# A change to a kernel

A Trainium2 kernel in Tile for eight cores. Each change is traced through the code before it is run; then its result is given, and at the end why.

## The inputs

From the reference program:

~~~python
D_MODEL = 1024
BATCH = 1
SEQ = 2048
DEPTH = 1
N_ATTN_HEADS = 4
ATTN_HEAD_DIM = 64
ATTN_V_DIM = 2 * ATTN_HEAD_DIM
ATTN_WIDTH = N_ATTN_HEADS * ATTN_V_DIM
LRU_WIDTH = D_MODEL - ATTN_WIDTH
LRU_BLOCKS = 8
LRU_BLOCK_DIM = LRU_WIDTH // LRU_BLOCKS
LRU_CONV_WIDTH = 4
LRU_CONV_LEFT = 2
LRU_C = 8.0
N_DIRECTIONS = 2
IN_WIDTH = 3 * ATTN_WIDTH + 2 * LRU_WIDTH
D_FF = 2816
FFN_CONV_WIDTH = 3
FFN_CONV_LEFT = (FFN_CONV_WIDTH - 1) // 2
Q_BLOCK = 128
NORM_EPS = 1e-6
kernel_name = "hymba_diffattn_rglru_convglu_encoder"
_drawn_inputs = setup_float32
def setup_float32(seed: int = 0) -> dict:
    key = jax.random.key(0)
    ks = jax.random.split(key, 24)
    f32 = jnp.float32
    def nrm(k, shape, scale):
        return jax.random.normal(k, shape, f32) * scale
    a0 = jax.random.uniform(ks[12], (DEPTH, N_DIRECTIONS, LRU_WIDTH), f32, 0.9, 0.999)
    s0 = a0 ** (1.0 / LRU_C)
    lru_lambda = jnp.log(s0) - jnp.log1p(-s0)
    return {
        "x": jax.random.normal(ks[0], (BATCH, SEQ, D_MODEL), f32),
        "attn_norm_g": 1.0 + nrm(ks[1], (DEPTH, D_MODEL), 0.02),
        "w_in": nrm(ks[2], (DEPTH, D_MODEL, IN_WIDTH), D_MODEL ** -0.5),
        "lambda_q1": nrm(ks[3], (DEPTH, ATTN_HEAD_DIM), 0.1),
        "lambda_k1": nrm(ks[4], (DEPTH, ATTN_HEAD_DIM), 0.1),
        "lambda_q2": nrm(ks[5], (DEPTH, ATTN_HEAD_DIM), 0.1),
        "lambda_k2": nrm(ks[6], (DEPTH, ATTN_HEAD_DIM), 0.1),
        "subln_g": 1.0 + nrm(ks[7], (DEPTH, ATTN_V_DIM), 0.02),
        "lru_conv_w": nrm(ks[8], (DEPTH, LRU_CONV_WIDTH, LRU_WIDTH), LRU_CONV_WIDTH ** -0.5),
        "lru_conv_b": nrm(ks[9], (DEPTH, LRU_WIDTH), 0.02),
        "lru_w_a": nrm(ks[10], (DEPTH, N_DIRECTIONS, LRU_BLOCKS, LRU_BLOCK_DIM, LRU_BLOCK_DIM), LRU_BLOCK_DIM ** -0.5),
        "lru_b_a": nrm(ks[11], (DEPTH, N_DIRECTIONS, LRU_WIDTH), 0.1),
        "lru_w_x": nrm(ks[13], (DEPTH, N_DIRECTIONS, LRU_BLOCKS, LRU_BLOCK_DIM, LRU_BLOCK_DIM), LRU_BLOCK_DIM ** -0.5),
        "lru_b_x": nrm(ks[14], (DEPTH, N_DIRECTIONS, LRU_WIDTH), 0.1),
        "lru_lambda": lru_lambda,
        "w_out": nrm(ks[15], (DEPTH, D_MODEL, D_MODEL), D_MODEL ** -0.5),
        "ffn_norm_g": 1.0 + nrm(ks[16], (DEPTH, D_MODEL), 0.02),
        "w_up": nrm(ks[17], (DEPTH, D_MODEL, 2 * D_FF), D_MODEL ** -0.5),
        "ffn_conv_w": nrm(ks[18], (DEPTH, FFN_CONV_WIDTH, 2 * D_FF), FFN_CONV_WIDTH ** -0.5),
        "ffn_conv_b": nrm(ks[19], (DEPTH, 2 * D_FF), 0.02),
        "w_down": nrm(ks[20], (DEPTH, D_FF, D_MODEL), D_FF ** -0.5),
        "final_norm_g": 1.0 + nrm(ks[21], (D_MODEL,), 0.02),
    }
def setup_float32(seed=0):
    import zlib
    import numpy as np
    out = dict(_drawn_inputs(seed))
    spreads = {}
    factors = {'lambda_q1': 3.932,
     'lambda_k1': 2.854,
     'lambda_q2': 8.0,
     'subln_g': 5.196,
     'lru_b_a': 5.804,
     'lru_b_x': 4.545,
     'ffn_norm_g': 4.282,
     'ffn_conv_b': 4.373,
     'final_norm_g': 2.746}
    for name, (base, spread) in spreads.items():
        noise = np.random.default_rng([zlib.crc32(name.encode()), seed]).standard_normal(out[name].shape)
        drawn = base * np.exp(spread * noise) if base else spread * noise
        out[name] = __import__('jax').numpy.asarray(drawn.astype(out[name].dtype))
    for name, factor in factors.items():
        out[name] = (out[name] * factor).astype(out[name].dtype)
    return out
def setup_inputs():
    return {k: jnp.asarray(v).astype(jnp.bfloat16) for k, v in setup_float32(0).items()}
~~~

## The kernel

This version passes the check below.

~~~python
import numpy as np
import ml_dtypes
import concourse.bass as bass
import concourse.tile as tile
from concourse.kernels.custom_comms.operand import get_peer_info
from concourse.libnrt import ArmIdentity
from concourse import mybir
BF = mybir.dt.bfloat16
F32 = mybir.dt.float32
AF = mybir.ActivationFunctionType
ALU = mybir.AluOpType
AX = mybir.AxisListType
GROUPS = [list(range(8))]
EPS = 1e-6
D = 1024
S = 2048
DFF = 2816
KB = 1024
def input_shard_spec():
    ch = ("core_a", "core_b", "hbm")
    return {
        "x": (None, ch, None),
        "lru_conv_w": (None, None, ch),
        "lru_conv_b": (None, ch),
        "lru_w_a": (None, None, ch, None, None),
        "lru_b_a": (None, None, ch),
        "lru_w_x": (None, None, ch, None, None),
        "lru_b_x": (None, None, ch),
        "lru_lambda": (None, None, ch),
    }
def _tables():
    bf = ml_dtypes.bfloat16
    t = np.arange(S)
    hi, lo = (t // 128) * 128.0, (t % 128) * 1.0
    one, zero = np.ones(S), np.zeros(S)
    aug = np.zeros((8, 3, 5, S), np.float32)
    corr = np.zeros((8, 128, 128), np.float32)
    sc = np.zeros((8, 4), np.float32)
    j = np.arange(128)[:, None]
    i = np.arange(128)[None, :]
    for r in range(8):
        c = 8.0 * 2.0 ** (-2 * (r // 2 + 1))
        aug[r, 0] = np.stack([-c * hi, -c * lo, one, one, zero])
        aug[r, 1] = -aug[r, 0]
        aug[r, 1, 2:4] = -1.0
        aug[r, 2] = np.stack([one, one, c * hi, c * lo, one])
        corr[r] = -2.0 * c * np.maximum(j - i, 0)
        sc[r] = [1.0 - r % 2, -(r % 2), 0.0 if r == 0 else 1.0, 0.0 if r == 7 else 1.0]
    return aug.astype(bf), corr.astype(bf), sc
def kernel(tc, ins, outs):
    nc = tc.nc
    with tc.tile_pool(name="sb", bufs=1) as sb, tc.tile_pool(
        name="ps", bufs=1, space=bass.MemoryType.PSUM
    ) as ps:
        ET = mybir.EngineType
        with tc.manual_schedule(engines={ET.PE, ET.Activation, ET.DVE, ET.Pool, ET.SP}):
            _body(tc, nc, ins, outs, sb, ps)
def _body(tc, nc, ins, outs, sb, ps):
    pe, act, dve, pool, sp = nc.tensor, nc.scalar, nc.vector, nc.gpsimd, nc.sync
    cnt = [0]
    def T(shape, dt, off, name):
        cnt[0] += 1
        n = f"{name}_{cnt[0]}"
        return sb.tile(shape, dt, offset=off, name=n, tag=n)
    def P(shape, bank, name, dt=F32):
        cnt[0] += 1
        n = f"{name}_{cnt[0]}"
        return ps.tile(shape, dt, offset=bank * 2048, name=n, tag=n)
    cur = [0]
    def C(shape, dt, name):
        size = int(np.prod(shape[1:])) * (2 if dt == BF else 4)
        size = (size + 31) // 32 * 32
        t = T(shape, dt, cur[0], name)
        cur[0] += size
        return t
    pid = nc.partition_id()
    aug_np, corr_np, sc_np = _tables()
    id_d = nc.inline_tensor(np.eye(128).astype(ml_dtypes.bfloat16), name="id_tab")
    aug_d = nc.inline_tensor(aug_np, name="aug_tab")
    sc_d = nc.inline_tensor(sc_np, name="sc_tab")
    ct_d = nc.inline_tensor(corr_np, name="corr_tab")
    halo_d = nc.dram_tensor("halo_rows", [8, 2, D], BF)
    ident_t = C([128, 128], BF, "ident")
    corr_t = C([128, 128], BF, "corr")
    ident, corr = ident_t[:], corr_t[:]
    ident2t = C([128, 64], BF, "ident2t")
    eps = C([128, 2], F32, "eps")
    sct = C([128, 4], F32, "sct")
    gatt = C([128, 8], BF, "gatt")
    gatt32 = C([128, 8], F32, "gatt32")
    gffn = C([128, 8], BF, "gffn")
    gffn32 = C([128, 8], F32, "gffn32")
    gsub = C([128, 1], BF, "gsub")
    gsub32 = C([128, 1], F32, "gsub32")
    gfin = C([128, D], BF, "gfin")
    cwr = C([44, 4, 128], BF, "cwr")
    cw32 = C([128, 4, 44], F32, "cw32")
    lpar = C([128, 8], BF, "lpar")
    lpar32 = C([128, 8], F32, "lpar32")
    kk = C([128, 6], F32, "kk")
    wga = C([128, 2, 64], BF, "wga")
    wgx = C([128, 2, 64], BF, "wgx")
    dg = C([128, 4, 128], BF, "dg")
    lq = C([128, 4, 64], BF, "lq")
    lp = C([128, 2, 64], F32, "lp")
    ls = C([128, 4], F32, "ls")
    fac = C([128, 1], F32, "fac")
    ssq = C([128, 4], F32, "ssq")
    mhalf = C([128, 4], F32, "mhalf")
    half = C([128, 1], F32, "half")
    rs = C([128, 16], F32, "rs")
    rso = C([128, 8], F32, "rso")
    fss = C([128, 8], F32, "fss")
    hcol = C([128, 8, 2], BF, "hcol")
    O_WOUT = 9 * KB
    assert cur[0] <= O_WOUT, cur[0]
    O_WUP = O_WOUT + 16 * KB
    O_WDN = O_WUP + 88 * KB
    O_R = O_WDN + 44 * KB
    cur[0] = O_R
    rQ = C([128, 8, 512], BF, "rQ")
    QR = C([128, 8, 256], BF, "QR")
    V = C([128, 16, 129], BF, "V")
    O_PT = cur[0]
    cur[0] += 6 * KB
    oS = [C([128, 8, 128], BF, "oS") for _ in range(2)]
    cS = [C([128, 8, 128], BF, "cS") for _ in range(2)]
    yr = C([128, 4, 256], BF, "yr")
    O_YSD = cur[0]
    ysd = C([64, 8, 256], BF, "ysd")
    xm = C([128, 2, D], BF, "xm")
    O_X2 = cur[0]
    x2 = C([128, 2, D], F32, "x2")
    O_TMP = cur[0]
    rG = T([64, 8, 256], BF, O_X2, "rG")
    win = T([128, 8, 2560], BF, O_WUP, "win")
    o = O_WUP + 44 * KB
    hT = T([128, 8, 256], BF, o, "hT")
    xs = T([128, 2, D], BF, o + 4 * KB, "xs")
    junk = T([128, 2, D], BF, o + 8 * KB, "junk")
    sV = T([128, 8, 2, 129], BF, o + 12 * KB, "sV")
    o = O_WUP + 66 * KB
    sX = T([64, 8, 256], BF, o, "sX")
    sG = T([64, 8, 256], BF, o + 4 * KB, "sG")
    sQ = T([64, 8, 512], BF, o + 8 * KB, "sQ")
    x = ins["x"]
    w_in = ins["w_in"]
    act.dma_start(out=lpar[:, 7:8], in_=ins["lru_lambda"].rearrange("o d c -> (d c) o"))
    act.dma_start(out=ident, in_=id_d[:, :])
    for t in range(2):
        sp.dma_start(out=xm[:, t, :], in_=x[0, t * 128 : (t + 1) * 128, :])
    sp.dma_start(out=gatt[:], in_=ins["attn_norm_g"][0, :].rearrange("(k p) -> p k", p=128))
    def load_win(c0, n):
        sp.dma_start(
            out=win[:, :, c0 : c0 + n], in_=w_in[0, :, c0 : c0 + n].rearrange("(k p) c -> p k c", p=128)
        )
    for c0 in (1536, 1792, 2048, 2304):
        load_win(c0, 256)
    for c0 in (0, 512):
        load_win(c0, 256)
    for i, nm in enumerate(("lambda_q1", "lambda_k1", "lambda_q2", "lambda_k2")):
        sp.dma_start(out=lq[:, i, :], in_=ins[nm][:, :].to_broadcast([128, 64]))
    pool.dma_start(out=lpar[0:64, 0:4], in_=ins["lru_conv_w"][0].rearrange("t c -> c t"))
    for d in range(2):
        pool.dma_start(out=lpar[64 * d : 64 * d + 64, 4:5], in_=ins["lru_conv_b"].rearrange("o c -> c o"))
    pool.dma_start(out=lpar[:, 5:6], in_=ins["lru_b_a"].rearrange("o d c -> (d c) o"))
    pool.dma_start(out=lpar[:, 6:7], in_=ins["lru_b_x"].rearrange("o d c -> (d c) o"))
    pool.dma_start(out=wga[0:64], in_=ins["lru_w_a"][0, :, 0].rearrange("d i j -> i d j"))
    pool.dma_start(out=wgx[0:64], in_=ins["lru_w_x"][0, :, 0].rearrange("d i j -> i d j"))
    warm = T([128, 512], BF, O_PT, "warm")
    dve.memset(warm[:], 0.0)
    dve.memset(eps[:, 0:1], EPS)
    dve.memset(mhalf[:], -0.5)
    dve.memset(half[:], 0.5)
    xr = T([128, S + 4], BF, O_WDN, "xr")
    dve.memset(xr[64:128, :], 0.0)
    pw = P([128, 512], 7, "pwarm")
    def warmup(n):
        for _ in range(n):
            pe.matmul(pw[:], warm[:, 0:128], warm[:], start=True, stop=True)
    warmup(16)
    def rstd(ap, eps=EPS):
        if eps:
            pool.tensor_scalar(ap, ap, eps, None, ALU.add)
        pool.tensor_tensor(ap, ap, mhalf[:, 0 : ap.shape[1]], ALU.pow)
    act.activation(junk[:, 0, :], xm[:, 0, :], AF.Square, scale=D**-0.5, accum_out=ssq[:, 0:1])
    dve.tensor_tensor_reduce(
        junk[:, 1, :], xm[:, 1, :], xm[:, 1, :], 1.0 / D, EPS, ALU.mult, ALU.add, ssq[:, 1:2]
    )
    dve.tensor_copy(gatt32[:], gatt[:])
    dve.tensor_copy(kk[:, 0:1], lpar[:, 7:8])
    act.activation(kk[:, 1:2], kk[:, 0:1], AF.Abs)
    act.activation(kk[:, 1:2], kk[:, 1:2], AF.Exp, scale=-1.0)
    act.activation(kk[:, 1:2], kk[:, 1:2], AF.Ln, bias=1.0)
    rstd(ssq[:, 0:1])
    rstd(ssq[:, 1:2], 0.0)
    for t in range(2):
        dve.tensor_scalar(xs[:, t, :], xm[:, t, :], ssq[:, t : t + 1], None, ALU.mult)
    for t in range(2):
        tp = [P([128, 4, 128], 2 * t + e, "tp", BF) for e in range(2)]
        for e in range(2):
            for k in range(4):
                pe.transpose(tp[e][:, k, :], xs[:, t, (4 * e + k) * 128 : (4 * e + k + 1) * 128], ident)
        for k in range(4):
            for e in range(2):
                dst, g = hT[:, 4 * e + k, t * 128 : (t + 1) * 128], gatt32[:, 4 * e + k : 4 * e + k + 1]
                if e:
                    act.activation(dst, tp[e][:, k, :], AF.Copy, scale=g)
                else:
                    dve.tensor_scalar(dst, tp[e][:, k, :], g, None, ALU.mult)
    warmup(6)
    for t_ in (wga, wgx, dg):
        dve.memset(t_[64:128], 0.0)
    dve.memset(xr[0:64, 0:2], 0.0)
    dve.memset(xr[0:64, S + 2 : S + 4], 0.0)
    dve.memset(sV[:, :, :, 128:129], 1.0)
    dve.tensor_scalar(kk[:, 2:3], kk[:, 0:1], -1.0, 0.0, ALU.mult, ALU.max)
    dve.tensor_tensor(kk[:, 3:4], kk[:, 1:2], kk[:, 2:3], ALU.add)
    dve.tensor_scalar(kk[:, 4:5], kk[:, 3:4], -4.0, None, ALU.mult)
    dve.tensor_scalar(kk[:, 5:6], kk[:, 3:4], 4.0, None, ALU.mult)
    kneg, kpos = kk[:, 4:5], kk[:, 5:6]
    nbk = [0]
    def proj(c0, name):
        nbk[0] += 1
        pg = P([128, 256], 4 + nbk[0] % 4, name)
        for k in range(8):
            pe.matmul(pg[:], win[:, k, c0 : c0 + 128], hT[:, k, :], start=k == 0, stop=k == 7)
        return pg
    def proj_qk(m):
        pg = proj(128 * m, "pq")
        for e in range(2):
            dve.tensor_copy(sQ[:, 2 * m + e, 0:256], pg[64 * e : 64 * e + 64, :])
        pg = proj(512 + 128 * m, "pk")
        for e in range(2):
            act.copy(sQ[:, 2 * m + e, 256:512], pg[64 * e : 64 * e + 64, :])
    def proj_v(t):
        nbk[0] += 1
        pv = P([128, 4, 128], 6 + t, "pv")
        for k in range(8):
            pe.matmul(
                pv[:], hT[:, k, t * 128 : (t + 1) * 128], win[:, k, 1024:1536], start=k == 0, stop=k == 7
            )
        for c in range(2):
            dve.tensor_copy(sV[:, c::2, t, 0:128], pv[:])
    def alltoall(dst, src, pattern="R p S c -> S p R c", **kw):
        with tc.collective(replica_groups=GROUPS, shared_outs=[dst], sems=1) as cc:
            (recv,) = cc.sems
            cc.remote_dma_broadcast_einops(dst, src, remote_sem=recv, rearrange=pattern, **kw)
            cc.wait_inc(recv, 16, acquire=[dst])
    xcb = T([128, S], BF, O_WDN + 5 * KB, "xcb")
    th_r = T([128, S], F32, O_WDN + 9 * KB, "th_r")
    th_i = T([128, S], BF, O_WDN + 17 * KB, "th_i")
    aa = T([128, S], F32, O_WDN + 21 * KB, "aa")
    tau = T([128, S], BF, O_WDN + 29 * KB, "tau")
    uu = T([128, S], BF, O_WDN + 33 * KB, "uu")
    hh = T([128, S], BF, O_WDN + 9 * KB, "hh")
    def conv(c):
        px = P([128, 512], c, "px")
        for t in range(4):
            pe.matmul(px[:], dg[:, t, :], xr[:, c * 512 + t : c * 512 + t + 512], start=t == 0, stop=t == 3)
        dve.tensor_scalar(xcb[:, c * 512 : c * 512 + 512], px[:], lpar32[:, 4:5], None, ALU.add)
    def gates(c):
        cs = slice(c * 512, (c + 1) * 512)
        for w, i, dst in ((wga, 5, th_r), (wgx, 6, th_i)):
            pr = P([128, 512], i - 3, "pr")
            pe.matmul(pr[:], w[:].rearrange("i d j -> i (d j)"), xcb[:, cs], start=True, stop=True)
            act.activation(dst[:, cs], pr[:], AF.Tanh, bias=lpar32[:, i : i + 1], scale=0.5)
        act.activation(aa[:, cs], th_r[:, cs], AF.Exp, bias=kneg, scale=kneg)
        act.activation(tau[:, cs], th_r[:, cs], AF.Tanh, bias=kpos, scale=kpos)
        dve.scalar_tensor_tensor(th_i[:, cs], th_i[:, cs], 1.0, xcb[:, cs], ALU.add, ALU.mult)
        dve.scalar_tensor_tensor(uu[:, cs], aa[:, cs], 0.25, aa[:, cs], ALU.mult, ALU.mult)
        dve.scalar_tensor_tensor(tau[:, cs], uu[:, cs], 0.25, tau[:, cs], ALU.add, ALU.mult)
    def lru_sqrt(c):
        cs = slice(c * 512, (c + 1) * 512)
        act.activation(tau[:, cs], tau[:, cs], AF.Sqrt)
    def lru_u(c):
        cs = slice(c * 512, (c + 1) * 512)
        dve.tensor_tensor(uu[:, cs], tau[:, cs], th_i[:, cs], ALU.mult)
    for m in range(4):
        pg = proj(1536 + 128 * m, "pxr")
        dve.tensor_copy(sX[:, 2 * m, :], pg[0:64, :])
        act.copy(sX[:, 2 * m + 1, :], pg[64:128, :])
    alltoall(xr[0:64, 2 : S + 2].rearrange("p (R c) -> p R c", R=8), sX[:])
    for c0 in (256, 768):
        pool.tensor_copy(win[0:1, 0, c0 : c0 + 1], xr[0:1, 2:3])
        load_win(c0, 256)
    for m in range(4):
        pg = proj(2048 + 128 * m, "pgr")
        for e in range(2):
            act.activation(sG[:, 2 * m + e, :], pg[64 * e : 64 * e + 64, :], AF.Gelu_apprx_tanh)
        if m == 1:
            dve.tensor_copy(lpar32[:, 4:8], lpar[:, 4:8])
            dve.tensor_copy(lpar32[0:64, 0:4], lpar[0:64, 0:4])
            dve.tensor_scalar(lpar32[:, 5:7], lpar32[:, 5:7], 0.5, None, ALU.mult)
            for h in range(2):
                hs = slice(64 * h, 64 * h + 64)
                dve.tensor_copy(ident2t[hs, :], ident[hs, hs])
                for t in range(4):
                    dve.tensor_scalar(
                        dg[0:64, t, hs], ident[0:64, 0:64], lpar32[0:64, t : t + 1], None, ALU.mult
                    )
    alltoall(rG[:], sG[:])
    for c0 in (1024, 1280):
        pool.tensor_copy(win[0:1, 0, c0 : c0 + 1], rG[0:1, 0, 0:1])
        load_win(c0, 256)
    pool.memset(rQ[64:128], 0.0)
    pool.memset(QR[64:128], 0.0)
    pool.dma_start(out=corr, in_=ct_d[bass.ds(pid, 1), :, :].rearrange("o p f -> p (o f)"))
    pool.dma_start(out=sct[:], in_=sc_d[bass.ds(pid, 1), :].to_broadcast([128, 4]))
    for t_, i in ((rQ[64:69, :, 0:256], 0), (QR[64:69, :, :], 1), (rQ[64:69, :, 256:512], 2)):
        pool.dma_start(
            out=t_, in_=aug_d[bass.ds(pid, 1), i, :, :].rearrange("o r (R t) -> (o r) R t", R=8)
        )
    conv(0)
    conv(1)
    proj_qk(0)
    gates(0)
    conv(2)
    conv(3)
    proj_qk(1)
    gates(1)
    proj_qk(2)
    gates(2)
    proj_qk(3)
    alltoall(rQ[0:64], sQ[:])
    gates(3)
    dve.tensor_tensor(lp[:], lq[:, 0:4:2, :], lq[:, 1:4:2, :], ALU.mult)
    dve.tensor_reduce(ls[:, 0:2], lp[:], AX.X, ALU.add)
    act.activation(ls[:, 2:4], ls[:, 0:2], AF.Exp)
    for c in range(4):
        lru_sqrt(c)
    proj_v(0)
    dve.tensor_copy(QR[0:64, :, :], rQ[0:64, :, 0:256])
    proj_v(1)
    alltoall(V[:].rearrange("p (R t) c -> p R (t c)", R=8), sV[:].rearrange("p S t c -> p S (t c)"))
    for c in range(4):
        lru_u(c)
    dve.tensor_tensor(ls[:, 0:1], ls[:, 2:3], ls[:, 3:4], ALU.subtract)
    dve.tensor_scalar(ls[:, 1:2], ls[:, 0:1], 0.2, None, ALU.add)
    dve.scalar_tensor_tensor(fac[:], ls[:, 1:2], sct[:, 1:2], sct[:, 0:1], ALU.mult, ALU.add)
    sp.dma_start(out=gffn[:], in_=ins["ffn_norm_g"][0, :].rearrange("(k p) -> p k", p=128))
    sp.dma_start(out=gsub[:], in_=ins["subln_g"].rearrange("o p -> p o"))
    for t in range(3):
        sp.dma_start(out=cwr[:, t, :], in_=ins["ffn_conv_w"][0, t, :].rearrange("(k p) -> k p", p=128))
    sp.dma_start(out=cwr[:, 3, :], in_=ins["ffn_conv_b"][0, :].rearrange("(k p) -> k p", p=128))
    sp.dma_start(out=gfin[:], in_=ins["final_norm_g"].rearrange("(o n) -> o n", o=1).to_broadcast([128, D]))
    wout = T([128, 8, D], BF, O_WOUT, "wout")
    w_out = ins["w_out"]
    pool.tensor_copy(wout[0:1, 0, 0:1], V[0:1, 0, 0:1])
    for f in range(4):
        sp.dma_start(out=wout[:, f, :], in_=w_out[0, 128 * f : 128 * f + 128, :])
    for r in range(8):
        sp.dma_start(
            out=wout[16 * r : 16 * r + 16, 4:8, :],
            in_=w_out[0, 512 + 64 * r : 576 + 64 * r, :].rearrange("(f p) n -> p f n", p=16),
        )
    wup = [T([128, 2, 2 * DFF], BF, O_WUP + 22 * KB * q, "wup") for q in range(4)]
    wdn = [T([128, D], BF, O_WDN + 2 * KB * f, "wdn") for f in range(22)]
    def load_wup(i, after):
        k, h = i // 2, i % 2
        dst = wup[k // 2][:, k % 2, h * DFF : (h + 1) * DFF]
        pool.tensor_copy(dst[0:1, 0:1], after)
        sp.dma_start(out=dst, in_=ins["w_up"][0, k * 128 : k * 128 + 128, h * DFF : (h + 1) * DFF])
    def load_wdn(f, after):
        dst = wdn[f][:]
        pool.tensor_copy(dst[0:1, 0:1], after)
        sp.dma_start(out=dst, in_=ins["w_down"][0, f * 128 : f * 128 + 128, :])
    steps = [(par, hf, jp) for par in range(2) for hf in range(2) for jp in range(8)]
    pts, pos = {}, {}
    def scores(g):
        par, hf, jp = steps[g]
        blocks = [par + 2 * (4 * hf + b) for b in range(4)]
        ts = slice(par * 128, par * 128 + 128)
        qv = [rQ[:, 4 * hf : 4 * hf + 4, ts], QR[:, 4 * hf : 4 * hf + 4, ts]]
        s = P([128, 2, 512], 4 * (1 - g % 2), "s")
        for jj in range(2):
            j = 2 * jp + jj
            kt = rQ[:, jp, 256 + jj * 128 : 384 + jj * 128]
            nr = sum(1 for b in blocks if b < j)
            dia = j in blocks
            if nr:
                pe.matmul(
                    s[:, jj, 0 : nr * 128], kt, qv[1][:, 0:nr, :], start=True, stop=True, skip_group_check=True
                )
            if nr < 4:
                pe.matmul(
                    s[:, jj, nr * 128 : 512], kt, qv[0][:, nr:4, :], start=True, stop=not dia,
                    skip_group_check=True,
                )
            if dia:
                pe.matmul(
                    s[:, jj, nr * 128 : nr * 128 + 128], ident, corr, start=False, stop=True,
                    skip_group_check=True,
                )
        pt = T([128, 2, 512], BF, O_PT + 2 * KB * (g % 3), "pt")
        act.activation(pt[:], s[:], AF.Exp, scale=0.125)
        pts[g] = pt
    def pv(g):
        par, hf, jp = steps[g]
        if jp == 0:
            pos[g // 8] = [P([128, 2, 129], 6 + b, "po") for b in range(2)]
        po = pos[g // 8]
        for b2 in range(2):
            for jj in range(2):
                j = 2 * jp + jj
                for e in range(2):
                    b = 2 * b2 + e
                    pe.matmul(
                        po[b2][:, e, :], pts[g][:, jj, b * 128 : (b + 1) * 128], V[:, j, :],
                        start=j == 0 and e == 0, stop=j == 15, skip_group_check=True,
                    )
        if jp == 7:
            g0 = (g // 8) * 4
            for b in range(2):
                r2 = rs[:, g0 + 2 * b : g0 + 2 * b + 2]
                dve.reciprocal(r2, po[b][:, :, 128:129])
                dve.tensor_scalar(r2, r2, fac[:, 0:1], None, ALU.mult)
                for e in range(2):
                    c = 2 * b + e
                    dve.tensor_scalar(
                        oS[par][:, 4 * hf + c, :], po[b][:, e, 0:128], rs[:, g0 + c : g0 + c + 1], None, ALU.mult
                    )
    def attn(g0, g1, fill):
        for g in range(g0, g1):
            if g + 1 < 32:
                scores(g + 1)
            if g % 2 == 0:
                load_wup(g // 2, pts[g][0:1, 0, 0:1])
            pv(g)
            for fn in fill.get(g, ()):
                fn()
    def lru_scan():
        dve.tensor_tensor_scan(hh[0:64, :], aa[0:64, :], uu[0:64, :], 0.0, ALU.mult, ALU.add)
        dve.tensor_tensor_scan(
            hh[64:128, ::-1], aa[64:128, ::-1], uu[64:128, ::-1], 0.0, ALU.mult, ALU.add
        )
    def lru_out(c):
        py = P([64, 2, 256], 2 + c % 2, "py")
        pe.matmul(py[:], ident2t[:], hh[:, c * 512 : (c + 1) * 512], start=True, stop=True)
        dve.tensor_tensor(
            ysd[:, 2 * c : 2 * c + 2, :], py[:], rG[:, 2 * c : 2 * c + 2, :], ALU.mult
        )
    def lru_send():
        alltoall(yr[:], ysd[:], "R (f p) S c -> S (R p) f c", sizes=dict(f=4))
    hf1 = T([128, 8, 128], BF, O_TMP, "hf1")
    hf2 = T([128, 8, 134], BF, O_YSD, "hf2")
    class Mix:
        def __init__(self, t):
            ob = O_WDN + 22 * KB + 7 * KB * t
            self.t = t
            self.od = T([128, 4, 128], BF, ob, "od")
            self.osq = T([128, 4, 128], BF, ob + KB, "osq")
            self.onT = T([128, 4, 128], BF, ob + 2 * KB, "onT")
            self.hs = T([128, D], BF, ob + 3 * KB, "hs")
            self.xq = T([128, D], BF, ob + 5 * KB, "xq")
        def a(self):
            t, od = self.t, self.od
            dve.tensor_tensor(od[:], cS[t][:, 0:8:2, :], cS[t][:, 1:8:2, :], ALU.add)
            self.ro = rso[:, 4 * t : 4 * t + 4]
            for h in range(4):
                if t == 0:
                    dve.tensor_tensor_reduce(
                        self.osq[:, h, :], od[:, h, :], od[:, h, :], 1.0 / 128, EPS, ALU.mult, ALU.add,
                        self.ro[:, h : h + 1],
                    )
                else:
                    act.activation(
                        self.osq[:, h, :], od[:, h, :], AF.Square, scale=128**-0.5, accum_out=self.ro[:, h : h + 1]
                    )
            rstd(self.ro, EPS * t)
        def b(self):
            od = self.od
            for h in range(4):
                dve.tensor_scalar(od[:, h, :], od[:, h, :], self.ro[:, h : h + 1], None, ALU.mult)
        def b2(self):
            od = self.od
            tq = P([128, 4, 128], 2, "tq", BF)
            for h in range(4):
                pe.transpose(tq[:, h, :], od[:, h, :], ident)
            if self.t == 0:
                dve.tensor_scalar(self.onT[:], tq[:], gsub32[:, 0:1], None, ALU.mult)
            else:
                act.activation(self.onT[:], tq[:], AF.Copy, scale=gsub32[:, 0:1])
        def c(self, i):
            t = self.t
            if i == 0:
                self.px2 = [P([128, 512], 2 + h, "px2") for h in range(2)]
            ts = slice(t * 128, (t + 1) * 128)
            h = i // 2
            for f in range(4 * (i % 2), 4 * (i % 2) + 4):
                lhs = yr[:, f, ts] if f < 4 else self.onT[:, f - 4, :]
                pe.matmul(
                    self.px2[h][:], lhs, wout[:, (f + 4) % 8, h * 512 : (h + 1) * 512], start=f == 0, stop=f == 7
                )
            if i % 2:
                hsl = slice(h * 512, (h + 1) * 512)
                dve.tensor_tensor(x2[:, t, hsl], self.px2[h][:], xm[:, t, hsl], ALU.add)
        def d(self):
            t = self.t
            self.ss = fss[:, t : t + 1]
            if t == 0:
                dve.tensor_tensor_reduce(
                    self.xq[:], x2[:, t, :], x2[:, t, :], 1.0 / D, EPS, ALU.mult, ALU.add, self.ss
                )
            else:
                act.activation(self.xq[:], x2[:, t, :], AF.Square, scale=D**-0.5, accum_out=self.ss)
            rstd(self.ss, EPS * t)
        def e(self):
            t, hs = self.t, self.hs
            if t == 0:
                dve.tensor_scalar(hs[:], x2[:, t, :], self.ss, None, ALU.mult)
            else:
                act.activation(hs[:], x2[:, t, :], AF.Copy, scale=self.ss)
        def f(self):
            tp = P([128, 8, 128], 2, "tpn", BF)
            for k in range(8):
                pe.transpose(tp[:, k, :], self.hs[:, k * 128 : (k + 1) * 128], ident)
            for k in range(8):
                g = gffn32[:, k : k + 1]
                if self.t == 0:
                    dve.tensor_scalar(hf1[:, k, :], tp[:, k, :], g, None, ALU.mult)
                elif k % 2:
                    dve.tensor_scalar(hf2[:, k, 5:133], tp[:, k, :], g, None, ALU.mult)
                else:
                    act.activation(hf2[:, k, 5:133], tp[:, k, :], AF.Copy, scale=g)
    def ffn_params():
        pc = P([128, 4, 44], 3, "pc", BF)
        for i in range(4):
            pe.transpose(pc[:, i, :], cwr[:, i, :], ident[0:44, 0:44])
        dve.tensor_copy(cw32[:], pc[:])
        dve.tensor_copy(gffn32[:], gffn[:])
        dve.tensor_scalar(gsub32[:], gsub[:], 0.8, None, ALU.mult)
    scores(0)
    fill = {0: [lru_scan], 8: [lambda: lru_out(0), lambda: lru_out(1)], 9: [lambda: lru_out(2), lambda: lru_out(3)],
            10: [lru_send], 12: [ffn_params]}
    attn(0, 16, fill)
    alltoall(cS[0][:], oS[0][:])
    m0, m1 = Mix(0), Mix(1)
    attn(16, 32, {18: [m0.a], 19: [m0.b], 20: [m0.b2], 22: [lambda: m0.c(0)], 23: [lambda: m0.c(1)], 24: [lambda: m0.c(2)],
                  25: [lambda: m0.c(3)], 26: [m0.d], 28: [m0.e], 29: [m0.f]})
    alltoall(cS[1][:], oS[1][:])
    gt1 = T([128, 22, 128], BF, O_R, "gt1")
    gt2 = T([128, 22, 132], BF, O_R + 6 * KB, "gt2")
    nfb = [0]
    def up(hsrc, n, gt, g0, fill):
        m = n - 2
        prev = None
        def finish(f, ac, gl):
            act.activation(gl[:, 0:m], ac[:, 0, 0:m], AF.Gelu_apprx_tanh)
            pool.tensor_tensor(gt[:, f, g0 : g0 + m], gl[:, 0:m], ac[:, 1, 0:m], ALU.mult)
        for f in range(22):
            nfb[0] += 1
            i = nfb[0]
            pu = P([128, 2, n], (0, 1, 4, 5)[i % 4], "pu")
            ac = T([128, 2, 132], F32, O_R + 12 * KB + 1056 * (i % 6), "ac")
            gl = T([128, 132], BF, O_R + 12 * KB + 6336 + 288 * (i % 6), "gl")
            fis = (f, f + 22)
            for half, fi in enumerate(fis):
                for k in range(8):
                    pe.matmul(
                        pu[:, half, :], wup[k // 2][:, k % 2, fi * 128 : (fi + 1) * 128], hsrc[:, k, :],
                        start=k == 0, stop=k == 7,
                    )
            for half, fi in enumerate(fis):
                act.activation(
                    ac[:, half, 0:m], pu[:, half, 1 : m + 1], AF.Identity,
                    bias=cw32[:, 3, fi : fi + 1], scale=cw32[:, 1, fi : fi + 1],
                )
            for tap in (0, 2):
                for half, fi in enumerate(fis):
                    dve.scalar_tensor_tensor(
                        ac[:, half, 0:m], pu[:, half, tap : tap + m], cw32[:, tap, fi : fi + 1], ac[:, half, 0:m],
                        ALU.mult, ALU.add,
                    )
            if prev:
                finish(*prev)
            prev = (f, ac, gl)
            for fn in fill.get(f, ()):
                fn()
        finish(*prev)
    def halo():
        with tc.collective(replica_groups=GROUPS, shared_outs=[halo_d[:, :, :]], sems=2) as cc:
            for i, src in enumerate((m0.hs[0:1, :], m1.hs[127:128, :])):
                cc.remote_dma_broadcast_einops(
                    halo_d[:, i, :], src, remote_sem=cc.sems[i], repeat="R p c -> S (R p) c"
                )
                cc.wait_inc(cc.sems[i], 16, acquire=[halo_d[:, i, :]])
        with nc.allow_non_contiguous_dma(reason="halo"):
            for i, off in ((0, 7), (1, 1)):
                sp.dma_start(
                    out=hcol[:, :, i],
                    in_=halo_d[bass.ds((pid + off) % 8, 1), 1 - i, :].rearrange("o (k p) -> p (o k)", p=128),
                )
    def halo_in():
        for i, col in ((0, 0), (1, 133)):
            dve.scalar_tensor_tensor(
                hf2[:, :, col], hcol[:, :, i], sct[:, 2 + i : 3 + i], gffn32[:], ALU.mult, ALU.mult
            )
        dve.tensor_copy(hf2[:, :, 1:3], hf1[:, :, 0:2])
        dve.tensor_copy(hf2[:, :, 3:5], hf1[:, :, 126:128])
    def wd(f0, f1):
        def run():
            for f in range(f0, f1):
                load_wdn(f, hf2[0:1, 0, 133:134] if f >= 11 else cS[1][0:1, 0, 0:1])
        return run
    up(hf1, 128, gt1, 1, {2: [m1.a], 4: [m1.b], 6: [m1.b2, wd(0, 3)], 7: [lambda: m1.c(0), wd(3, 6)], 8: [lambda: m1.c(1)],
                          9: [lambda: m1.c(2)], 10: [lambda: m1.c(3)], 11: [m1.d, wd(6, 11)], 13: [m1.e, halo], 15: [m1.f],
                          20: [halo_in, wd(11, 22)]})
    up(hf2, 134, gt2, 0, {})
    pool.tensor_copy(gt1[:, :, 0:128:127], gt2[:, :, 0:4:3])
    by_logical = {}
    for k in range(128):
        a = ArmIdentity(k, n=128)
        by_logical[a.logical] = a.pa
    def route(logical):
        info = get_peer_info(by_logical[logical], by_logical[logical - logical % 8])
        return info.peer_pid, info.peer_routing_id, info.peer_dma_mask
    ev = [T([128, 8, D], BF, O_WUP + 20 * KB + 16 * KB * t, "ev") for t in range(2)]
    with tc.collective(replica_groups=GROUPS, shared_outs=[ev[0][:], ev[1][:]], sems=2) as cc:
        cc.wait_entry_barrier(synchronizes=[])
        for t in (1, 0):
            gsrc = gt2[:, :, 4:132] if t else gt1
            pd = [P([128, 512], (6 if t else 2) + h, "pd") for h in range(2)]
            xo = T([128, D], F32, O_WUP + 4 * KB * t, "xo")
            jk = T([128, D], BF, O_WUP + 8 * KB + 2 * KB * t, "jk")
            fin = T([128, D], BF, O_WUP + 12 * KB + 2 * KB * t, "fin")
            xg = T([128, D], F32, O_WUP + 52 * KB + 4 * KB * t, "xg")
            fs = fss[:, 2 + 3 * t : 5 + 3 * t]
            for h in range(2):
                hsl = slice(h * 512, (h + 1) * 512)
                for f in range(22):
                    pe.matmul(
                        pd[h][:], gsrc[:, f, :], wdn[f][:, hsl], start=f == 0, stop=f == 21
                    )
                dve.tensor_tensor(xo[:, hsl], pd[h][:], x2[:, t, hsl], ALU.add)
                act.activation(jk[:, hsl], xo[:, hsl], AF.Square, scale=D**-0.5, accum_out=fs[:, h : h + 1])
                if h == 0:
                    pool.tensor_scalar(fs[:, 2:3], fs[:, 0:1], EPS, None, ALU.add)
                dve.tensor_tensor(xg[:, hsl], xo[:, hsl], gfin[:, hsl], ALU.mult)
            pool.tensor_tensor(fs[:, 2:3], fs[:, 2:3], fs[:, 1:2], ALU.add)
            rstd(fs[:, 2:3], 0.0)
            act.activation(fin[:, 512:D], xg[:, 512:D], AF.Copy, scale=fs[:, 2:3])
            dve.tensor_scalar(fin[:, 0:512], xg[:, 0:512], fs[:, 2:3], None, ALU.mult)
            rows = outs[0][0].rearrange("(r t p) n -> t p r n", r=8, t=2)[t]
            for arm in tc.SwitchCoreId([mybir.EngineType.Pool, mybir.EngineType.SP], n=128):
                r = arm.logical % 8
                if r:
                    to, chip, mask = route(arm.logical)
                    cc.remote_dma(
                        ev[t][:, r, :], fin[:], remote_sem=cc.sems[t], pid=to, routing_id=chip, dma_engine_mask=mask
                    )
                else:
                    sp.dma_start(out=rows[:, 0, :], in_=fin[:])
                    got = sum(route(arm.logical + q)[2].bit_count() for q in range(1, 8))
                    cc.wait_inc(cc.sems[t], got, acquire=[ev[t][:, 1:8, :]])
                    sp.dma_start(out=rows[:, 1:8, :], in_=ev[t][:, 1:8, :])
~~~

## The check

Each version is built for the chip and then run in the instruction-level simulator with its race detector on. The run must end, and the outputs must be finite and agree with the reference within bounds. A version can fail by a data race, a semaphore race, a deadlock, NaN or inf, wrong values, a read of memory that it has not written, or a refusal by the build. The simulator fills memory that was never written with NaN and refuses most reads of bytes that still belong to an earlier tile. Tile gives a tile its slot at its first write; tiles of one tag take their slots in the order in which the code first writes them, while other ready work may be reordered; a deadlock over slots is found when the kernel is built.

## Change 1, to the kernel above

~~~diff
--- before.py
+++ after.py
@@ -79,6 +79,7 @@
     aug_d = nc.inline_tensor(aug_np, name="aug_tab")
     sc_d = nc.inline_tensor(sc_np, name="sc_tab")
     ct_d = nc.inline_tensor(corr_np, name="corr_tab")
+    rowmax_d = nc.dram_tensor("rowmax", [16, 128], BF)
     halo_d = nc.dram_tensor("halo_rows", [8, 2, D], BF)
     ident_t = C([128, 128], BF, "ident")
     corr_t = C([128, 128], BF, "corr")
@@ -111,6 +112,14 @@
     rs = C([128, 16], F32, "rs")
     rso = C([128, 8], F32, "rso")
     fss = C([128, 8], F32, "fss")
+    ones2 = C([128, 2], BF, "ones2")
+    nmx = C([128, 2], BF, "nmx")
+    gd = C([1, 4], F32, "gd")
+    flag = C([1, 1], mybir.dt.int32, "flag")
+    mx = C([128, 16, 4], F32, "mx")
+    mxb = C([128, 16], F32, "mxb")
+    nmax = C([128, 16], BF, "nmax")
+    nmaxT = C([16, 128], BF, "nmaxT")
     hcol = C([128, 8, 2], BF, "hcol")
     O_WOUT = 9 * KB
     assert cur[0] <= O_WOUT, cur[0]
@@ -124,6 +133,7 @@
     O_PT = cur[0]
     cur[0] += 6 * KB
     oS = [C([128, 8, 128], BF, "oS") for _ in range(2)]
+    O_CS = cur[0]
     cS = [C([128, 8, 128], BF, "cS") for _ in range(2)]
     yr = C([128, 4, 256], BF, "yr")
     O_YSD = cur[0]
@@ -174,6 +184,9 @@
     dve.memset(half[:], 0.5)
     xr = T([128, S + 4], BF, O_WDN, "xr")
     dve.memset(xr[64:128, :], 0.0)
+    dve.memset(ones2[:], 0.0)
+    dve.memset(ones2[0:64, 0:1], 1.0)
+    dve.memset(ones2[64:128, 1:2], 1.0)
     pw = P([128, 512], 7, "pwarm")
     def warmup(n):
         for _ in range(n):
@@ -333,6 +346,10 @@
     dve.tensor_copy(QR[0:64, :, :], rQ[0:64, :, 0:256])
     proj_v(1)
     alltoall(V[:].rearrange("p (R t) c -> p R (t c)", R=8), sV[:].rearrange("p S t c -> p S (t c)"))
+    sq = T([128, 4, 512], BF, O_CS, "sq")
+    for h in range(2):
+        qk = rQ[0:64, 4 * h : 4 * h + 4, :]
+        dve.tensor_tensor(sq[64 * h : 64 * h + 64], qk, qk, ALU.mult)
     for c in range(4):
         lru_u(c)
     dve.tensor_tensor(ls[:, 0:1], ls[:, 2:3], ls[:, 3:4], ALU.subtract)
@@ -367,7 +384,7 @@
         sp.dma_start(out=dst, in_=ins["w_down"][0, f * 128 : f * 128 + 128, :])
     steps = [(par, hf, jp) for par in range(2) for hf in range(2) for jp in range(8)]
     pts, pos = {}, {}
-    def scores(g):
+    def scores(g, again=False, slot=None):
         par, hf, jp = steps[g]
         blocks = [par + 2 * (4 * hf + b) for b in range(4)]
         ts = slice(par * 128, par * 128 + 128)
@@ -392,12 +409,12 @@
                     s[:, jj, nr * 128 : nr * 128 + 128], ident, corr, start=False, stop=True,
                     skip_group_check=True,
                 )
-        pt = T([128, 2, 512], BF, O_PT + 2 * KB * (g % 3), "pt")
+        pt = pts[g] if again else T([128, 2, 512], BF, O_PT + 2 * KB * (g % 3 if slot is None else slot), "pt")
         act.activation(pt[:], s[:], AF.Exp, scale=0.125)
         pts[g] = pt
     def pv(g):
         par, hf, jp = steps[g]
-        if jp == 0:
+        if jp == 0 and g // 8 not in pos:
             pos[g // 8] = [P([128, 2, 129], 6 + b, "po") for b in range(2)]
         po = pos[g // 8]
         for b2 in range(2):
@@ -424,6 +441,8 @@
         for g in range(g0, g1):
             if g + 1 < 32:
                 scores(g + 1)
+            if g == 0:
+                norms()
             if g % 2 == 0:
                 load_wup(g // 2, pts[g][0:1, 0, 0:1])
             pv(g)
@@ -530,8 +549,50 @@
         dve.tensor_copy(cw32[:], pc[:])
         dve.tensor_copy(gffn32[:], gffn[:])
         dve.tensor_scalar(gsub32[:], gsub[:], 0.8, None, ALU.mult)
+    def norms():
+        pn = P([128, 16, 2], 2, "pn")
+        for i in range(16):
+            blk = sq[:, i // 4, (i % 4) * 128 : (i % 4) * 128 + 128]
+            pe.matmul(pn[:, i, :], blk, ones2[:], start=True, stop=True, skip_group_check=True)
+        pv4 = pn[:].rearrange("p (R s t) h -> p s R t h", s=2, t=2)
+        for i in range(2):
+            dve.tensor_reduce(nmx[:, i : i + 1], pv4[:, i], AX.XYZ, ALU.max)
+    def bound():
+        pm = P([1, 2, 128], 3, "pm")
+        for i in range(2):
+            pe.matmul(pm[:, i, :], nmx[:, i : i + 1], ident, start=True, stop=True, skip_group_check=True)
+        dve.tensor_reduce(gd[:, 0:2], pm[:], AX.X, ALU.max)
+        dve.tensor_tensor(gd[:, 2:3], gd[:, 0:1], gd[:, 1:2], ALU.mult)
+        dve.tensor_scalar(flag[:], gd[:, 2:3], (60.0 * 8.0) ** 2, None, ALU.is_gt)
+    def guard(g1):
+        unsafe = nc.values_load(flag[:], min_val=0, max_val=1)
+        with tc.If(unsafe > 0):
+            for B in range(16):
+                R, ts = B // 2, slice((B % 2) * 128, (B % 2) * 128 + 128)
+                pr = [P([128, 512], b, "prow") for b in range(4)]
+                for j in range(16):
+                    out = pr[j // 4][:, (j % 4) * 128 : (j % 4) * 128 + 128]
+                    q = rQ[:, R, ts] if j <= B else QR[:, R, ts]
+                    kt = rQ[:, j // 2, 256 + (j % 2) * 128 : 384 + (j % 2) * 128]
+                    pe.matmul(out, q, kt, start=True, stop=j != B, skip_group_check=True)
+                    if j == B:
+                        pe.matmul(out, corr, ident, start=False, stop=True, skip_group_check=True)
+                for b in range(4):
+                    dve.tensor_reduce(mx[:, B, b : b + 1], pr[b][:], AX.X, ALU.max)
+            dve.tensor_reduce(mxb[:], mx[:], AX.X, ALU.max)
+            dve.tensor_scalar(nmax[:], mxb[:], -1.0, None, ALU.mult)
+            pT = P([16, 128], 0, "pT", BF)
+            pe.transpose(pT[:], nmax[:], ident)
+            dve.tensor_copy(nmaxT[:], pT[:])
+            sp.dma_start(out=rowmax_d[:, :], in_=nmaxT[:])
+            for row in (rQ[68:69, :, 0:256], QR[68:69, :, :]):
+                sp.dma_start(out=row, in_=rowmax_d[:, :].rearrange("(o R a) q -> o R (a q)", o=1, a=2))
+            for g in range(g1):
+                scores(g, slot=(g1 + 1 + g % 2) % 3)
+                pv(g)
+            scores(g1, again=True)
     scores(0)
-    fill = {0: [lru_scan], 8: [lambda: lru_out(0), lambda: lru_out(1)], 9: [lambda: lru_out(2), lambda: lru_out(3)],
+    fill = {0: [bound, lru_scan], 3: [lambda: guard(4)], 8: [lambda: lru_out(0), lambda: lru_out(1)], 9: [lambda: lru_out(2), lambda: lru_out(3)],
             10: [lru_send], 12: [ffn_params]}
     attn(0, 16, fill)
     alltoall(cS[0][:], oS[0][:])
~~~

### Trace

1. The diff, hunk by hunk.
 - `rowmax_d`: a DRAM scratch tensor [16,128] bf16.
 - Eight new constants in the `C` area: `ones2, nmx, gd, flag, mx, mxb, nmax, nmaxT`.
 - `O_CS` records the offset of `cS`.
 - Three memsets fill `ones2`.
 - `sq` [128,4,512] bf16 is placed at `O_CS` and gets squares of `rQ[0:64]`.
 - `scores` gains `again` and `slot`; `pv` keeps an existing `pos` entry.
 - `attn` calls `norms()` at g=0.
 - `norms` (bank 2), `bound` (bank 3), and `guard` (a `tc.If` using banks 0–3, 4–5, 6–7, the `O_PT` slots and row 68 of `rQ`/`QR`).
 - `fill` adds `bound` at 0 and `guard(4)` at 3.

2. Space, since `assert cur[0] <= O_WOUT` bounds it at 9216 bytes. Old entries: ident 256, corr 256, ident2t 128 make 640; eps through gsub32 are eight of 32, giving 896; gfin 2944; cwr 3968; cw32 4672; lpar, lpar32, kk 4768; wga, wgx 5280; dg 6304; lq 6816; lp 7328; ls, fac, ssq, mhalf, half 7488; rs 7552; rso, fss, hcol 7648. New entries: 32+32+32+32+256+64+32+256 = 736. The total is 8384. The assertion holds, and `O_R` is set separately, so nothing later moves.

3. `sq` against `cS`. `sq` needs 4·512·2 = 4096 bytes per partition, exactly the two `cS` tiles of 2048. Does a peer write `cS[0]` before `sq` has been read? The readers are the 16 matmuls in `norms` at g=0. The collective that names `cS[0]` in `shared_outs` comes after `attn(0, 16, fill)`, and its first write must take the bytes over from `sq`. Locally, PE completes matmuls in program order, and the sent `oS[0]` depends on later `pv` results. A peer's send is held by this core's ready signal, which the collective issues for its shared output. Nothing else lives at `O_CS` earlier: `warm` sits at `O_PT`, `rG` at `O_X2`, and the LRU tiles end at `O_WDN + 37 KB`. Closed.

4. Contents of `sq`. For h=0, `rQ[0:64, 0:4, :]` goes to partitions 0–63; for h=1, `rQ[0:64, 4:8, :]` goes to 64–127. Both inputs start at partition 0, so the quadrant-mismatch hang does not apply. `rQ[0:64]` was acquired by the alltoall and is already read by the preceding `QR` copy. All 128 partitions are written before PE reads.

5. `norms`. i=0: block R=0, columns 0–127, q first half. i=6: R=1, columns 256–383, k first half. i=15: R=3, columns 384–511, k second half. Thus i = 4R+2s+t, matching `"p (R s t) h -> p s R t h"`. Each product is [128 tokens, 2]; `ones2` separates the halves. The 16 starts share bank 2, but each is a single matmul. The Trainium skill (PSUM) states that `first_mm` clears bits and not data, so earlier outputs remain. The reduction has three free dims, R, t, h. Max into bf16 is not accumulation. Bank 2 is free: scores use 4–5 on even g and 0–1 on odd g, and `po` uses 6–7.

6. `bound`. `nmx[:, i:i+1]` as lhsT [128,1] with `ident` gives [1,128] rows in bank 3. `gd[:,0:2]` holds the maxima of q² and k²; the product goes to column 2; column 3 is never read. `flag` is int32, written as 0 or 1 from SBUF input. DVE waits for pn, PE waits for `nmx`, DVE waits for `pm`: each wait points at an earlier instruction, so no cycle forms. `lru_scan` follows and is only delayed.

7. Which way does the branch go? `hT` is normalised rows times a gain near 1, `w_in` has scale D^-0.5, and no factor scales it. Elements of q and k are near unit variance, so squared norms are near 64, with a maximum perhaps 130. The product near 17,000 is far below 480² = 230,400. `flag` is 0 on every core, so the block is built but skipped. The biases are non-positive, so the bound also covers the full score.

8. Does skipping leave a name pointing at unwritten bytes? Inside, `scores(g, slot=(g1 + 1 + g % 2) % 3)` with g1=4 gives slots 2, 0, 2, 0. `pts[0..3]` are rebound to tiles written only inside the block. After it, `attn` reads `pts[4]` (at g=4, both `load_wup(2, ...)` and `pv(4)`). `scores(g1, again=True)` keeps the tile first written outside, in slot 4%3 = 1, which the block's slots avoid. `pos[0]` exists already, so `pv(0)` reuses the same `po`. No later line uses `pts[0..3]`. Closed.

9. Orders across a skipped block. `scores(5)` writes s in banks 0–1; the last outside reader is exp(3), which `pv(3)` waited for on the same PE. exp(5) overwrites slot 2, read by `pv(2)`, earlier on PE than scores(5), and by Pool's `load_wup(1, pts[2])`. The Pool read is ordered only by the dependency that Tile keeps for the bytes of slot 2; Tile tracks accessors and releases, and treats an `If` as one unit. `lru_out` uses banks 2 and 3; their readers were DVE reductions that precede `flag`.

10. Build legality inside the block. `prow` tiles are one bank each, 16 pieces of 128 columns over four banks. Query blocks use `rQ` for j ≤ B, `QR` beyond, as `scores` does; B=0 uses `rQ` only at j=0, B=15 throughout. `corr` as lhsT against `ident` gives its transpose, matching [query, key]. It follows its own start matmul at once, so no other start intervenes. `pT` is bf16 for a bf16 transpose. `nmaxT` [16,128] goes to DRAM and returns as [1,8,256], matching row 68 of `rQ` and `QR`; that row is initialised as aug row 4, with ones in keys.

11. The DMA write and reads of `rowmax_d` sit on one SP queue, which the skill's DMA page says orders nothing by itself; a completion wait is needed. Tile's tracking supplies it if it covers this DRAM tensor, but the lines do not execute with `flag` = 0.

12. Control flow under `manual_schedule`: `SwitchCoreId` already branches there, and `values_load` reads a written [1,1] int32. `If` needs registers on every engine used; no printed line limits them.

13. Weighing: no certain fault appears. The riskiest access is exp(5) writing slot 2 after the skipped block; the Tile release chain plus PE order closes it. What remains is a chance of a build refusal or a synchronisation weakness around `tc.If`. The forecast is a pass.

Verdict before the run: it passes the check (chance of passing: 75 in 100).

### Result

The version passed the check.

## Why change 1 passed

A near version deadlocked:

~~~text
concourse.bass_interp.DeadlockException: Deadlock detected!
Tile pt_216_1209 (needed by I-1210, InstActivation from kernel.py::412) is waiting for a slot of tag 'pt_216' (without tag= or offset=, a tile's tag is its name) of pool 'sb' (bufs=1); live tiles on the bytes of that tag's free slots: pt_147_756.
If tiles on the same bytes must be live at the same time, give one of them other bytes, for example with offset= or a larger ring window.
Core 0, ins I-1211, InstMatmult from kernel.py::424 deadlocked waiting for instruction I-1210, InstActivation from kernel.py::412 to complete in instruction I-1211
[cut]
~~~

From that version to this one:

~~~diff
--- before.py
+++ after.py
@@ -80,4 +80,5 @@
     sc_d = nc.inline_tensor(sc_np, name="sc_tab")
     ct_d = nc.inline_tensor(corr_np, name="corr_tab")
+    rowmax_d = nc.dram_tensor("rowmax", [16, 128], BF)
     halo_d = nc.dram_tensor("halo_rows", [8, 2, D], BF)
     ident_t = C([128, 128], BF, "ident")
@@ -384,5 +385,5 @@
     steps = [(par, hf, jp) for par in range(2) for hf in range(2) for jp in range(8)]
     pts, pos = {}, {}
-    def scores(g, again=False):
+    def scores(g, again=False, slot=None):
         par, hf, jp = steps[g]
         blocks = [par + 2 * (4 * hf + b) for b in range(4)]
@@ -409,5 +410,5 @@
                     skip_group_check=True,
                 )
-        pt = pts[g] if again else T([128, 2, 512], BF, O_PT + 2 * KB * (g % 3), "pt")
+        pt = pts[g] if again else T([128, 2, 512], BF, O_PT + 2 * KB * (g % 3 if slot is None else slot), "pt")
         act.activation(pt[:], s[:], AF.Exp, scale=0.125)
         pts[g] = pt
@@ -584,10 +585,9 @@
             pe.transpose(pT[:], nmax[:], ident)
             dve.tensor_copy(nmaxT[:], pT[:])
+            sp.dma_start(out=rowmax_d[:, :], in_=nmaxT[:])
             for row in (rQ[68:69, :, 0:256], QR[68:69, :, :]):
-                sp.dma_start(
-                    out=row.rearrange("o R (a q) -> (o R) a q", a=2), in_=nmaxT[:].rearrange("(R a) q -> R a q", a=2)
-                )
+                sp.dma_start(out=row, in_=rowmax_d[:, :].rearrange("(o R a) q -> o R (a q)", o=1, a=2))
             for g in range(g1):
-                scores(g)
+                scores(g, slot=(g1 + 1 + g % 2) % 3)
                 pv(g)
             scores(g1, again=True)
~~~

The riskiest point is the probability slot that is still in use when the guarded block starts. `guard(4)` runs from `fill` at g=3, after `scores(4)` has written its tile in slot 4%3 = 1. That tile has not been consumed: the block's last line, `scores(g1, again=True)`, rewrites it, and after the block `load_wup(2, ...)` and `pv(4)` read it. It therefore stays live throughout the block.

The line that keeps this right is `scores(g, slot=(g1 + 1 + g % 2) % 3)`. With g1=4 it gives slots 2, 0, 2, 0 for g=0 to 3. Their outside tiles, `pts[2]` and `pts[3]`, have had their reads issued by then.

The near version called `scores(g)` and used `g % 3`: slots 0, 1, 2, 0. At g=1 it needed slot 1, whose release comes only after later lines. The message says so: `pt_216_1209` waits for a slot while `pt_147_756` is live on its bytes, and matmul I-1211 waits for activation I-1210. The message does not name the steps, but the number in a tile's name counts the tiles in the order of the code. By that count `pt_147` is the tile of `scores(4)`, that is `pts[4]`. After it come 64 `prow` tiles, `pT`, the `s` and `pt` of the block's g=0 and the `s` of its g=1, so `pt_216` is the block's g=1 tile, and I-1211 is a matmul of `pv(1)` that waits for its exponential.

The rule, stated by the message, is that a new tile cannot take bytes another tile still holds. A false condition does not help, since the block is laid out anyway. The other rewritten lines in `guard` have no shown link to that failure.

On a chip. No chip run of this version is shown, and a pass in the simulator leaves that open.

The trace in hindsight. Step 8 decided the case: it computed slots 2, 0, 2, 0, placed `pts[4]` in slot 1 and noted that it is rewritten by `again=True`. Step 13 instead ranked exp(5) on slot 2 as riskiest; step 9 closed that order partly by trusting Tile's release chain across a skipped block. The pass settles that doubt for the simulator, along with the build doubts of steps 10 and 12. Step 7's estimate that `flag` is 0 rests on assumed input statistics, and no run shown reports the branch taken. If it was skipped, the DRAM round trip of step 11 and the block's values remain not run.

To carry over. When a conditional block creates tiles at fixed offsets, list the tiles written before it and read after it, and check that no tile inside the block takes their bytes, even if the test's inputs never enter it.
